# A change to a kernel

A Trainium2 kernel in Tile. Each change is traced through the code before it is run; then its result is given, and at the end why.

## The inputs

From the reference program:

~~~python
D_MODEL = 1024
BATCH = 1
SEQ = 1024
DEPTH = 1
HEAD_DIM = 64
N_HEADS = D_MODEL // HEAD_DIM
N_KV_HEADS = N_HEADS // 4
ATTN_WIDTH = N_HEADS * HEAD_DIM
KV_WIDTH = N_KV_HEADS * HEAD_DIM
WINDOW = 128
BLOCK = 128
ROT_DIM = HEAD_DIM // 4
ROPE_THETA = 500000.0
RNN_WIDTH = D_MODEL
RNN_BLOCK_WIDTH = 256
RNN_N_BLOCKS = RNN_WIDTH // RNN_BLOCK_WIDTH
LRU_C = 8.0
CONV_WIDTH = 4
NORM_EPS = 1e-6
SPLIT_SIZES = (ATTN_WIDTH, KV_WIDTH, KV_WIDTH, ATTN_WIDTH,
               RNN_WIDTH, RNN_WIDTH,
               D_MODEL, D_MODEL)
IN_WIDTH = sum(SPLIT_SIZES)
SPLIT_POINTS = tuple(int(v) for v in np.cumsum(SPLIT_SIZES)[:-1])
kernel_name = "hybrid_swa_sink_rglru_gated_block"
_drawn_inputs = setup_inputs
def setup_inputs(seed: int = 0) -> dict:
    key = jax.random.key(seed)
    ks = jax.random.split(key, 20)
    f32 = jnp.float32
    nrm = lambda k, shape, scale: jax.random.normal(k, shape, f32) * scale
    s = jax.nn.sigmoid(jnp.zeros(()))
    del s
    a_c = jax.random.uniform(ks[12], (DEPTH, RNN_WIDTH), f32, 0.9, 0.999)
    a_base = a_c ** (1.0 / LRU_C)
    lam = jnp.log(a_base) - jnp.log1p(-a_base)
    return {
        "x": nrm(ks[0], (BATCH, SEQ, D_MODEL), 1.0),
        "c": nrm(ks[1], (BATCH, D_MODEL), 1.0),
        "positions": jnp.broadcast_to(jnp.arange(SEQ, dtype=jnp.int32), (BATCH, SEQ)),
        "w_ada": nrm(ks[2], (DEPTH, D_MODEL, 3 * D_MODEL), 0.1 * D_MODEL ** -0.5),
        "b_ada": nrm(ks[3], (DEPTH, 3 * D_MODEL), 0.01),
        "norm_g": 1.0 + nrm(ks[4], (DEPTH, D_MODEL), 0.02),
        "w_in": nrm(ks[5], (DEPTH, D_MODEL, IN_WIDTH), D_MODEL ** -0.5),
        "attn_sinks": nrm(ks[6], (DEPTH, N_HEADS), 0.5),
        "conv_w": nrm(ks[7], (DEPTH, CONV_WIDTH, RNN_WIDTH), CONV_WIDTH ** -0.5),
        "conv_b": nrm(ks[8], (DEPTH, RNN_WIDTH), 0.01),
        "rg_wa": nrm(ks[9], (DEPTH, RNN_N_BLOCKS, RNN_BLOCK_WIDTH, RNN_BLOCK_WIDTH), RNN_BLOCK_WIDTH ** -0.5),
        "rg_ba": nrm(ks[10], (DEPTH, RNN_WIDTH), 0.01),
        "rg_wx": nrm(ks[11], (DEPTH, RNN_N_BLOCKS, RNN_BLOCK_WIDTH, RNN_BLOCK_WIDTH), RNN_BLOCK_WIDTH ** -0.5),
        "rg_bx": nrm(ks[13], (DEPTH, RNN_WIDTH), 0.01),
        "rg_lambda": lam,
        "w_attn_proj": nrm(ks[14], (DEPTH, ATTN_WIDTH, D_MODEL), ATTN_WIDTH ** -0.5),
        "w_rnn_proj": nrm(ks[15], (DEPTH, RNN_WIDTH, D_MODEL), RNN_WIDTH ** -0.5),
        "w_out": nrm(ks[16], (DEPTH, D_MODEL, D_MODEL), D_MODEL ** -0.5),
        "final_g": 1.0 + nrm(ks[17], (D_MODEL,), 0.02),
    }
def setup_inputs(seed=0):
    import zlib
    import numpy as np
    out = dict(_drawn_inputs(seed))
    spreads = {}
    factors = {'b_ada': 8.0,
     'norm_g': 8.0,
     'attn_sinks': 64.0,
     'conv_b': 200.0,
     'rg_wa': 64.0,
     'rg_ba': 64.0,
     'rg_wx': 5.856,
     'rg_bx': 200.0,
     'rg_lambda': 42.784,
     'w_attn_proj': 8.0,
     'final_g': 25.71}
    for name, (base, spread) in spreads.items():
        noise = np.random.default_rng([zlib.crc32(name.encode()), seed]).standard_normal(out[name].shape)
        drawn = base * np.exp(spread * noise) if base else spread * noise
        out[name] = __import__('jax').numpy.asarray(drawn.astype(out[name].dtype))
    for name, factor in factors.items():
        out[name] = (out[name] * factor).astype(out[name].dtype)
    return out
~~~

## The kernel

This version passes the check below. Parts that the changes do not touch are left out, as marked.

~~~python
import math
from contextlib import ExitStack, nullcontext
from itertools import chain
import numpy as np
import concourse.bass as bass
import concourse.tile as tile
from concourse import mybir
from concourse.masks import make_identity
from concourse._compat import with_exitstack
F32 = mybir.dt.float32
F32R = mybir.dt.float32r
U32 = mybir.dt.uint32
# ... lines 13 to 18 left out
P = 128
S = 1024
D = 1024
KC = 8
HALF = 512
NH = 16
NG = 4
# ... lines 26 to 28 left out
PK_C, PK_BSH, PK_BSC, PK_NG, PK_CW, PK_CB, PK_BA, PK_BX, PK_LAM = (
# ... lines 30 to 38 left out
SL = [slice(0, HALF), slice(HALF, S)]
@with_exitstack
def tile_hybrid_block(ctx, tc, x, pk, rows, posr, posi, invf, c_row, w_ss, w_gate, w_main, w_v,
                      w_g, w_ap, w_rp, w_out, out):
    nc = tc.nc
    V, A, G, T = nc.vector, nc.scalar, nc.gpsimd, nc.tensor
    def dma(dst, src, eng=nc.sync):
        dst, src = (a.bitcast(F32) if a.dtype == F32R else a for a in (dst, src))
        return eng.dma_start(dst, src)
# ... lines 48 to 51 left out
    def pool(st, name, bufs=1, **kw):
        return st.enter_context(tc.tile_pool(name=name, bufs=bufs, reuse_waits="tile", **kw))
    const = ctx.enter_context(tc.tile_pool(name="const", bufs=1))
    w_ctx = ExitStack()
    pad = w_ctx.enter_context(tc.tile_pool(name="pad", bufs=1, side="right"))
    pad.tile([P, PAD_R // 4], F32, name="pad_r")
    wp = w_ctx.enter_context(tc.tile_pool(name="wp", bufs=1, side="right"))
    pb_ctx = ExitStack()
    pb = pb_ctx.enter_context(tc.tile_pool(name="pb", bufs=1, space=PSUM, side="right"))
# ... lines 61 to 66 left out
    def pcol(base, i):
        return pk_t[:, base + i:base + i + 1]
# ... lines 69 to 75 left out
    def cast(dst, src, scale=1.0):
        if scale == 1.0:
            A.copy(dst[0][:], src)
        else:
            A.activation(dst[0][:], src, AF.Copy, scale=scale)
    def rest(dst, src, scale=1.0):
        if scale == 1.0:
            V.tensor_tensor(out=dst[1][:], in0=src, in1=f32(dst[0][:]), op=ALU.subtract)
        else:
            V.scalar_tensor_tensor(out=dst[1][:], in0=src, scalar=scale, in1=f32(dst[0][:]),
                                   op0=ALU.mult, op1=ALU.subtract)
    def split(dst, src, scale=1.0):
        cast(dst, src, scale)
        rest(dst, src, scale)
        return dst
    def load_w(src, scale=1.0):
        t = [load_half(src[:, SL[i]]) for i in range(2)]
        return [split(slot(), t[i], scale) for i in range(2)]
    cs_d = tc.dram_tile([24, S], F32, name="cs_d")
    cs4_d = tc.dram_tile([24, 4, S], F32, name="cs4_d")
    k_d = tc.dram_tile([512, S], F32, name="k_d")
    v_d = tc.dram_tile([P, 8, NG, 64], F32, name="v_d")
    vs_d = [tc.dram_tile([P, 8, P], F32, name=f"vs_d{g}") for g in range(NG)]
    dv_d = [tc.dram_tile([P, 8, P], F32, name=f"dv_d{g}") for g in range(NG)]
    gate_d = tc.dram_tile([1, D], F32, name="gate_d")
    q_d = [tc.dram_tile([512, S], F32, name=f"q_d{g}") for g in range(NG)]
    ga_d = [tc.dram_tile([2, P, S], F32, name=f"ga_d{g}") for g in range(NG)]
    sma_d = [tc.dram_tile([P, S], F32, name=f"sma_d{c}") for c in range(KC)]
    smr_d = [tc.dram_tile([P, S], F32, name=f"smr_d{c}") for c in range(KC)]
    yh_d = [tc.dram_tile([P, S], F32, name=f"yh_d{c}") for c in range(KC)]
    yl_d = [tc.dram_tile([P, S], F32, name=f"yl_d{c}") for c in range(KC)]
    sgr_d = [tc.dram_tile([P, S], F32, name=f"sgr_d{c}") for c in range(KC)]
# ... lines 108 to 117 stand in the diff
                a = hba.tile([P, HALF], F32R, name=f"{nm}a{kc}")
                b = b12.tile([P, HALF], F32R, name=f"{nm}b{kc}")
                lst.append([a[:], b[:]])
# ... lines 121 to 126 stand in the diff
          hx.tile([P, S], F32, tag="X", name="xT") for kc in range(KC)]
    def mm_k(ps, w, kc, terms="hl", xh=hh, xl=hl):
        h, l = w[kc // 4]
        c0 = (kc % 4) * P
        w_h, w_l = h[:, c0:c0 + P], l[:, c0:c0 + P]
        prods = [(w_h, xh), (w_l, xh)] if "h" in terms else []
        if "l" in terms:
            prods.append((w_h, xl))
        for ww, xx in prods:
            for hf in range(2):
                mm = T.matmul(ps[hf], ww, xx[kc][hf],
                              start=(kc == 0 and ww is w_h and xx is xh),
                              stop=(kc == KC - 1 and xx is xl))
        return mm
    def new_ps():
        t = psm.tile([P, 1024], F32, tag="main", name="pmain")
        return [t[:, SL[0]], t[:, SL[1]]]
    with ExitStack() as st:
        sp = st.enter_context(tc.tile_pool(name="start", bufs=1, side="right"))
# ... lines 146 to 156 left out
        for hf in range(2):
            T.matmul(bk[hf], one_row[:], c_row_t[:, SL[hf]], start=True, stop=True)
            A.copy(c_bc[:, SL[hf]], bk[hf])
# ... lines 160 to 167 left out
        def load_xt(i):
            t = sp.tile([P, D], F32, tag="xt", name="xt", bufs=10)
            dma(t[:], x[i * P:(i + 1) * P, :])
            xt.append(t)
# ... lines 172 to 176 left out
        def modulate(kc):
# ... lines 178 to 184 left out
            V.scalar_tensor_tensor(out=g1, in0=mods[:, 8 + kc:9 + kc],
                                   scalar=bsc1[:, kc:kc + 1], in1=pcol(PK_NG, kc),
                                   op0=ALU.add, op1=ALU.mult)
            V.tensor_tensor(out=shf, in0=shf, in1=pcol(PK_BSH, kc), op=ALU.add)
            return g1, shf
        def load_start(i):
            w = load_w(w_main[i], 0.125 if i == 2 else 1.0)
            starts.append((w, new_ps() if i < 2 else bk[2:]))
# ... lines 193 to 210 left out
        a1 = sub("a1", ang[:], t2[:])
        t1 = rnd("t1", a1[:], 2.0 ** 9)
        a0 = sub("a0", a1[:], t1[:])
# ... lines 214 to 217 left out
        def weighted(name, which):
            t = tiny(name)
            for i, (piece, unit) in enumerate(pieces):
# ... lines 221 to 255 left out
        for hf in range(2):
# ... lines 257 to 271 left out
            for kc in range(KC):
# ... lines 273 to 276 left out
                A.copy(xT[kc][:, SL[hf]], pt)
# ... lines 278 to 282 left out
        for a in range(3):
            dma(cs_d[a * 8:(a + 1) * 8, :].rearrange("f (b t) -> (f b) t", b=16),
                csn[:, a, :], G)
        dma(cs4_d, cs_d.unsqueeze(1).to_broadcast([24, 4, S]), G)
        for kc in range(KC):
# ... lines 288 to 296 left out
            for hf in range(2):
                last = A.copy(hh[kc][hf], xT[kc][:, SL[hf]])
            for hf in range(2):
                V.tensor_tensor(out=hl[kc][hf], in0=xT[kc][:, SL[hf]], in1=f32(hh[kc][hf]),
# ... lines 301 to 313 left out
    order.enter_context(tc.manual_schedule(engines={ET.PE, ET.Activation, ET.DVE, ET.Pool,
                                                    ET.SP}))
    hn = pool(h_ctx, "hn")
    nh = [hn.tile([P, S], F32R, name=f"nh{i}") for i in range(KC)]
    stp = pool(h_ctx, "stp")
    nl = [None] * KC
    B11 = [(hh[i][0], hl[i][0]) for i in range(4)]
    B21 = [(hh[i + 4][0], hl[i + 4][0]) for i in range(4)]
    B22 = [(hh[i + 4][1], hl[i + 4][1]) for i in range(4)]
    NT1, NT3, NT4, T2 = [], [], [], []
    def differences(i):
        b11, b12_ = xT[i][:, SL[0]], xT[i][:, SL[1]]
        b21, b22 = xT[i + 4][:, SL[0]], xT[i + 4][:, SL[1]]
        G.tensor_tensor(out=b11, in0=b11, in1=b12_, op=ALU.subtract)
        G.tensor_tensor(out=b12_, in0=b12_, in1=b22, op=ALU.subtract)
        G.tensor_tensor(out=b22, in0=b22, in1=b11, op=ALU.add)
        G.tensor_tensor(out=b21, in0=b21, in1=b22, op=ALU.subtract)
    def make_operands(i):
# ... lines 332 to 335 left out
        NT1.append((nh[i][:, SL[0]], nl[i][:, SL[0]]))
        NT3.append((nh[i][:, SL[1]], nl[i][:, SL[1]]))
        NT4.append((nh[i + 4][:, SL[0]], nl[i + 4][:, SL[0]]))
        T2.append((nh[i + 4][:, SL[1]], nl[i + 4][:, SL[1]]))
    W = {}
# ... lines 341 to 344 left out
    G.memset(ctab[64:128, :], 1.0)
    W["mgt"] = const.tile([P, P], U32, name="mgt")
    mf = rpp.tile([P, HALF], F32, tag="rh", name="mf", bufs=2)[:, :P]
    G.memset(mf, 1.0)
    G.affine_select(out=mf, in_=mf, pattern=[[1, P]], compare_op=ALU.is_gt, fill=0.0, base=0,
                    channel_multiplier=-1)
    G.tensor_copy(W["mgt"][:], mf)
    for b in range(2):
        dma(ctab[b * 32:(b + 1) * 32, :], cs4_d[0:8].rearrange("f j t -> (f j) t"), G)
    dma(stab[0:32, :], cs4_d[16:24].rearrange("f j t -> (f j) t"), G)
    dma(stab[32:64, :], cs4_d[8:16].rearrange("f j t -> (f j) t"), G)
    def blk(w=HALF):
        return stp.tile([P, HALF], F32, tag="c", name="c", bufs=5)[:, :w]
    def rope_a(src, th, dst):
        t = {}
        def f1():
# ... lines 361 to 363 left out
            V.tensor_tensor(out=t["ra"], in0=src(), in1=ctab[:, SL[th]], op=ALU.mult)
        def f2():
            sw = t["sw"][0:64, :]
            V.tensor_tensor(out=sw, in0=sw, in1=stab[:, SL[th]], op=ALU.mult)
            V.tensor_tensor(out=t["ra"][0:64, :], in0=t["ra"][0:64, :], in1=sw, op=ALU.add)
        return [("AD", 1.16, 0.69, f1), ("D", 0, 1.38, f2)] + rope_b(
            lambda: t["ra"], th, dst, 0)
    def rope_b(src, th, dst, r0=P):
# ... lines 372 to 375 left out
        def f2():
            t["l"] = rpp.tile([P, HALF], F32R, tag="rl", name="rlo", bufs=2)
            V.tensor_tensor(out=t["l"][:], in0=src(), in1=f32(t["h"][:]), op=ALU.subtract)
            dma(dst[r0:r0 + P, SL[th]], t["h"][:])
            dma(dst[r0 + 2 * P:r0 + 3 * P, SL[th]], t["l"][:])
        return [("A", 0.62, 0, f1), ("D", 0, 0.69, f2)]
    def now(*lists):
        for steps in zip(*lists):
            for st_ in steps:
                st_[3]()
    class Load:
        pe = act = dve = 0.0
    def put(st_):
        Load.act = max(Load.act, Load.pe) + st_[1]
        Load.dve = max(Load.dve, Load.pe) + st_[2]
        st_[3]()
    fixed = {}
    waiting = [], []
    def background(d):
        for n, todo in enumerate(waiting * 3):
            while todo and callable(todo[0]) and todo[0]():
                todo.pop(0)
            if not todo or callable(todo[0]):
                continue
            group, end = todo[0], Load.pe + d + (2.8 if n == 0 else 2.2 if n == 1 or "rush" in W else 0.0)
            a, v = (sum(st_[k] for st_ in group) for k in (1, 2))
            if (not a or max(Load.act, Load.pe) + a <= end) and (
                    not v or max(Load.dve, Load.pe) + v <= end):
                for st_ in todo.pop(0):
                    put(st_)
    def slots(d):
        t = []
        def f():
            t.append(W["slot"])
            return W["slot"] >= t[0] + d
        return f
    def at_slot(t, *steps):
        for i, st_ in enumerate(steps):
            for one in st_ if isinstance(st_, list) else [st_]:
                fixed.setdefault(t + i, []).append(one)
    SLOT, GATE = 2.75, 5.5
    def product(ps, w, b, first=True):
        h, l = w
        for kc in range(4):
            c = slice(kc * P, (kc + 1) * P)
            for i, (ww, xx_) in enumerate(((h, 0), (l, 0), (h, 1))):
# ... lines 422 to 424 left out
    class Pair:
        def __init__(self, c, sinks, scale=1.0):
            self.c, self.sinks, self.scale = c, sinks, scale
        def place(self, s, par, last):
            b1, b2, b3 = bk[0], bk[1 + par], bk[3]
            R, O, sc = {}, {}, self.scale
            self.ops, self.banks = O, (b1, b2, b3, bk[2 - par])
            def load(n):
                i, j = int(n[1]) - 1, int(n[2]) - 1
                return "S", 0, 0, lambda: R.__setitem__(
                    n, load_half(w_main[self.c + i][:, SL[j]]))
            def tsum(dst, a, b, op):
                def f():
                    R[dst] = wp.tile([P, HALF], F32, tag="ws", name="ws", bufs=3)[:]
                    V.tensor_tensor(out=R[dst], in0=R[a], in1=R[b], op=op)
# ... lines 440 to 445 left out
            def lo(n):
                return "D", 0, 0.69, lambda: rest(O[n], R[n], sc)
            SUB, ADD = ALU.subtract, ALU.add
            at_slot(s - 6, [load("A11"), load("A21")], load("A22"), load("A12"))
            at_slot(s - 2, [hi("A11"), tsum("S1", "A21", "A22", ADD)],
                    [hi("S1"), lo("A11"), tsum("S2", "S1", "A11", SUB)],
                    [lo("S1"), tsum("S3", "A21", "A11", SUB)],
                    hi("S2"),
                    [hi("A12"), lo("S2"), tsum("S4", "S2", "A12", SUB)],
                    [hi("S4"), lo("A12")], [hi("S3"), lo("S4")], lo("S3"))
            at_slot(s + (5 if last else 7), hi("A22"), lo("A22"))
# ... lines 457 to 462 left out
            at_slot(s + 1, ("A", 0.58, 0, lambda: A.copy(b1, b2)))
            at_slot(s + 2, keep("p5", b3))
            at_slot(s + 4, keep("u2", b2))
            at_slot(s + 5, *self.sinks["C11"](lambda: b1))
# ... lines 467 to 473 left out
            at_slot(s + 6, join(d12, "C12", lambda: T_["u2"][:], lambda: b3),
                    *k12(lambda: T_["C12"]))
            at_slot(s + 7, join(d22, "C22", lambda: b2, lambda: T_["p5"][:]),
                    *k22(lambda: T_["C22"]))
            if last:
                def add():
                    V.tensor_tensor(out=T_["u2"][:], in0=T_["u2"][:], in1=self.banks[3], op=ADD)
                at_slot(s + 7, keep("u2", b2), ("D", 0, 0.69, add),
                        *self.sinks["C21"](lambda: T_["u2"][:]))
            else:
                at_slot(s + self.sinks.get("late", 10), *self.sinks["C21"](lambda: b2))
# ... lines 485 to 489 left out
    behind = []
    def store(dst, src):
        if "att" in W:
            behind.append(lambda: dma(dst, src))
        else:
            dma(dst, src)
    def flush():
        while behind:
            behind.pop(0)()
    def tanh_sinks(dst, silu):
        def steps(j, th):
            def sink(s):
                t = {}
                def f1():
# ... lines 504 to 510 stand in the diff
                    store(dst[j][:, SL[th]], t["t"])
                return [("A", 0.62, 0, f1)] + ([("D", 0, 0.69, f2)] if silu else [])
            return sink
        return {"C11": steps(0, 0), "C12": (blk, steps(0, 1)), "C21": steps(1, 0),
                "C22": (blk, steps(1, 1))}
    def place(pairs):
        for i, p in enumerate(pairs):
            p.place(7 * i, i % 2, i == len(pairs) - 1)
    def run(pairs, extra):
        n = len(pairs)
        for t in range(-6, 7 * n + 14):
            i, k = divmod(t, 7)
            q = {0: (0, "A11", B11, 1, True), 1: (0, "S1", NT1, 2, True),
                 2: (-1, "A22", NT4, 1, False), 3: (0, "S2", T2, 1, False),
# ... lines 525 to 529 left out
            if 0 <= i + q[0] < n and t <= 7 * n:
                d = extra()
                p = pairs[i + q[0]]
# ... lines 533 to 535 left out
            for st_ in fixed.pop(t, ()):
                put(st_)
# ... lines 538 to 543 left out
    def open_rnn():
        rope_ctx.close()
        W["rn"] = pool(rn_ctx, "rnn")
    def xr_sinks(hb):
        xr = {}
        def row(ic):
            if "rn" not in W:
                open_rnn()
            if ic not in xr:
                xr[ic] = W["rn"].tile([P, S], F32, tag="xa", name="xr", bufs=2)
            return xr[ic]
        def copy(ic):
            return lambda s: [("A", 0.58, 0, lambda: A.copy(row(ic)[:, SL[0]], s()))]
        def half(ic):
            return lambda: row(ic)[:, SL[1]]
        def conv(ic):
            def add(s):
                c, t = 2 * hb + ic, {}
                x_ = xr[ic]
                def base():
                    t["xc"] = W["rn"].tile([P, S], F32, tag="xc", name="xc", bufs=2)
                    A.activation(t["xc"][:], x_[:], AF.Identity,
                                 scale=pcol(PK_CW + 24, c), bias=pcol(PK_CB, c))
                def tap(k):
                    o = t["xc"][:, 3 - k:]
                    V.scalar_tensor_tensor(out=o, in0=x_[:, :S - 3 + k],
                                           scalar=pcol(PK_CW + 8 * k, c), in1=o,
                                           op0=ALU.mult, op1=ALU.add)
                def hi():
                    t["h"] = W["rn"].tile([P, S], F32R, tag="xa", name="xch", bufs=2)
                    A.copy(t["h"][:], t["xc"][:])
                def lo():
                    t["l"] = W["rn"].tile([P, S], F32R, tag="xcl", name="xcl", bufs=2)
                    V.tensor_tensor(out=t["l"][:], in0=t["xc"][:], in1=f32(t["h"][:]),
                                    op=ALU.subtract)
                    W["xc", hb, ic] = (t["h"], t["l"], t["xc"])
                taps = [("D", 0, 1.28, lambda k=k: tap(k)) for k in (2, 1, 0)]
                waiting[1].extend([[("A", 1.06, 0, base)], slots(1), *[[t_] for t_ in taps]])
                load0, split0 = gate_weights(hb, 0)
                if ic == 1:
                    waiting[1].append(load0)
                waiting[1].extend([slots(1), [("A", 1.06, 0, hi)], slots(1),
                                   [("D", 0, 1.22, lo)]])
                if ic == 1:
                    waiting[1].extend(split0 + [lambda: start_gates(hb)])
            return add
        def c12(s):
            return []
        first = copy(0)
        other = copy(1)
        return {"C11": first, "C12": (half(0), lambda s: [("N", 0, 0, lambda: conv(0)(s))]),
                "C22": (half(1), lambda s: []),
                "C21": lambda s: other(s) + [("N", 0, 0, lambda: conv(1)(s))]}
    gq = []
    def gate_weights(hb, oc):
        t = {}
        def f0():
            t["r"] = load_half(w_g[2 * hb + oc])
        def f1():
            t["w"] = slot()
            cast(t["w"], t["r"])
        def f2():
            rest(t["w"], t["r"])
            W["gw", hb, oc] = t["w"]
            W["ready", hb, oc] = max(Load.act, Load.dve) + 0.4
        return [("S", 0, 0, f0)], [[("A", 0.62, 0, f1)], slots(1), [("D", 0, 0.69, f2)]]
    def ask(hb, oc):
        if ("g", (hb, oc)) not in W and (hb, oc) not in gq:
            gq.append((hb, oc))
        return ("g", (hb, oc)) in W
    def start_gates(hb):
# ... lines 615 to 629 stand in the diff
        if not gq or Load.pe < W.get(("ready", *gq[0]), 1e9):
            return 0.0
        hb, oc = gq.pop(0)
        wh, wl = W["gw", hb, oc]
        res = []
        for which in range(2):
            ps = psm.tile([P, 1024], F32, tag="main", name="pgate")
            for ic in range(2):
                h_, l_ = W["xc", hb, ic][:2]
                c0 = which * 256 + ic * P
                for i, (ww, xx_) in enumerate(((wh, h_), (wl, h_), (wh, l_))):
                    for hf in range(2):
                        W["pe"] = T.matmul(ps[:, SL[hf]], ww[:, c0:c0 + P], xx_[:, SL[hf]],
                                           start=(ic == 0 and i == 0),
                                           stop=(ic == 1 and i == 2))
            res.append(ps)
        W["g", (hb, oc)] = res
# ... lines 647 to 659 stand in the diff
        def d2():
            V.tensor_tensor(out=t["it"][:], in0=t["it"][:], in1=W["xc", hb, oc][2][:],
                            op=ALU.mult)
        def a3():
            A.activation(tl("th"), t["rz"][:], AF.Tanh)
        def a4():
            A.activation(tl("av"), t["rz"][:], AF.Exp, scale=-1.0)
        def a5():
            A.activation(t["rz"][:], t["av"][:], AF.Square)
        def d3():
            V.scalar_tensor_tensor(out=t["th"][:], in0=t["rz"][:], scalar=1.0, in1=t["th"][:],
                                   op0=ALU.add, op1=ALU.mult)
        def a6():
            A.activation(t["th"][:], t["th"][:], AF.Sqrt, scale=2.0 ** 20)
        def d4():
            V.scalar_tensor_tensor(out=t["it"][:], in0=t["th"][:], scalar=2.0 ** -10,
                                   in1=t["it"][:], op0=ALU.mult, op1=ALU.mult)
            dma(tl("gg", "th"), sgr_d[c])
        def d5():
            V.tensor_tensor_scan(out=t["rz"][:], data0=t["av"][:], data1=t["it"][:],
                                 initial=0.0, op0=ALU.mult, op1=ALU.add)
        def d6():
            V.tensor_tensor(out=t["rz"][:], in0=t["rz"][:], in1=t["gg"][:], op=ALU.mult)
        def a7():
            A.copy(tl("yh", "av", F32R), t["rz"][:])
            dma(yh_d[c], t["yh"][:], G if c == KC - 1 else nc.sync)
        def d7():
            V.tensor_tensor(out=tl("yl", "it", F32R), in0=t["rz"][:], in1=f32(t["yh"][:]),
                            op=ALU.subtract)
            dma(yl_d[c], t["yl"][:], G if c == KC - 1 else nc.sync)
        return [[[("A", 2.4, 0, a1)]], [[("A", 1.11, 0, a2), ("D", 0, 1.28, d1)]],
                [[("A", 2.35, 0, a3)], [("D", 0, 1.22, d2)]],
                [[("A", 1.06, 0, a4), ("A", 1.06, 0, a5)]], [[("D", 0, 1.22, d3)]],
                [[("A", 2.35, 0, a6)]], [[("D", 0, 1.22, d4)], [("D", 0, 2.29, d5)]],
                [[("D", 0, 1.22, d6)]], [[("A", 1.05, 0, a7)]], [[("D", 0, 1.22, d7)]]]
    def gate_row():
# ... lines 696 to 704 left out
        def step(c):
# ... lines 706 to 708 left out
            elif c == 0:
                V.tensor_scalar(out=t["acc"][:], in0=t[c][:], scalar1=pcol(PK_C, c),
                                scalar2=None, op0=ALU.mult)
            else:
                V.scalar_tensor_tensor(out=t["acc"][:], in0=t[c][:], scalar=pcol(PK_C, c),
                                       in1=t["acc"][:], op0=ALU.mult, op1=ALU.add)
        def last():
            psg = psm.tile([P, 1024], F32, tag="main", name="psg")
            for hf in range(2):
                T.matmul(psg[0:1, SL[hf]], pcol(PK_NG, 0), t["acc"][:, SL[hf]], start=True,
# ... lines 719 to 727 left out
        def spare(base):
            return pk_t[:, base:base + 8]
# ... lines 730 to 745 left out
        def lam_1():
# ... lines 747 to 751 left out
            V.memset(pcol(PK_NG, 0), 1.0)
        start()
        waiting[0].append(slots(5))
        todo = [[("A", 1.5, 0, lam_a)], [("D", 0, 1.0, lam_0)]]
        todo += [[("D", 0, 1.05, lambda j=j: [lam_j(j - i) for i in range(3)])]
                 for j in (8, 5, 2)]
        todo += [[("D", 0, 0.6, lam_1)]]
        for c in range(KC + 1):
            waiting[0].append([("D", 0, 1.28, lambda c=c: step(c))])
            if c + 2 <= KC:
                waiting[0].extend([slots(1), [("S", 0, 0, lambda c=c: load(c + 2))]])
            waiting[0].extend(todo[c:c + 1] or [slots(1)])
        waiting[0].extend([[("N", 0, 0, last)], slots(2), [("D", 0, 2.0, out_row)]])
    def v_prep(g):
# ... lines 766 to 775 left out
        def f2():
            for n_ in ("vs", "dv"):
                t[n_] = vpp.tile([P, 8, P], F32R, tag=n_, name=n_)
            A.copy(t["vs"][:, :, 0:64], t["v"][:])
            A.copy(t["dv"][:, :, 0:64], t["d"][:])
        def f3():
            for n_, d_, dst in (("v", "vs", vs_d), ("d", "dv", dv_d)):
                V.tensor_tensor(out=t[d_][:, :, 64:128], in0=t[n_][:],
                                in1=f32(t[d_][:, :, 0:64]), op=ALU.subtract)
                dma(dst[g], t[d_][:])
        waiting[1].extend([[("S", 0, 0, f0)], slots(4 if g else 7), [("D", 0, 0.85, f1)],
                           [("A", 1.24, 0, f2)], [("D", 0, 1.38, f3)]])
    at_ctx, psx_ctx = ExitStack(), ExitStack()
    at = psx = None
    U = {}
# ... lines 791 to 794 left out
        at = pool(at_ctx, "at", side="right")
# ... lines 796 to 798 left out
        load_kq(0)
        load_kq(1)
        load_v(0)
    def load_kq(m):
        g, t0 = m // 4, (m % 4) * 256
        ks = at.tile([P, 2, 384], F32R, tag="ks", name="ks", bufs=2)
        kv = k_d.rearrange("(b a r j) t -> j (a r) b t", b=2, a=2, r=32, j=4)[g]
        lo = P if t0 == 0 else 0
        for rep in range(2):
            dma(ks[rep * 64:(rep + 1) * 64, :, lo:], kv[:, :, t0 - P + lo:t0 + 256])
        qs = at.tile([P, 4, 256], F32R, tag="qs", name="qs", bufs=2)
        dma(qs[:], q_d[g].rearrange("(a j) t -> a j t", j=4)[:, :, t0:t0 + 256])
        U["kq", m] = ks, qs
    def load_v(m):
# ... lines 813 to 821 stand in the diff
        U["p", u] = px, at.tile([P, 2, 4], F32, tag="small", name="small", bufs=4)
        gs = slice(u // 8 * 4, u // 8 * 4 + 4)
        G.tensor_copy(px[:, :, P:P + 1], W["sink"][:, gs].unsqueeze(2))
    def scores(u):
        g, n = u // 8, u % 8
        ks, qs = U["kq", u // 2]
        qc = slice((n % 2) * P, (n % 2 + 1) * P)
        k0 = (n % 2) * P
        s_full = psx.tile([P, 1024], F32, tag="s", name="s_ps")
        s_ps = s_full[:].rearrange("p (j k) -> p j k", j=4)
        for j in range(4):
            o = s_ps[:, j, :] if n else s_ps[:, j, P:]
            for b in range(2):
                W["pe"] = T.matmul(o, qs[:, j, qc], ks[:, b, k0 + (0 if n else P):k0 + 256],
# ... lines 836 to 842 left out
    def maxima_d(u):
# ... lines 844 to 848 left out
        else:
            G.affine_select(out=p, in_=p, pattern=[[0, 4], [-1, P]], compare_op=ALU.is_ge,
                            fill=-1e30, base=0, channel_multiplier=1)
        V.tensor_reduce(out=sm[:, 0, :], in_=px[:], axis=AX.X, op=ALU.max, negate=True)
    def weights_a(u):
        s_ps, px, sm = U["s", u]
        for j in range(4):
            A.activation(px[:, j, :], px[:, j, :], AF.Exp, bias=sm[:, 0, j:j + 1],
# ... lines 857 to 869 left out
    def split_a(u):
        phc = at.tile([P, 4, P], F32R, tag="phc", name="phc")
        A.copy(phc[:], U["t", u][0][:])
        U["t", u].append(phc)
# ... lines 874 to 878 left out
    def masks(u):
        phc, plc = U["m", u]
        ms = []
        if u % 8:
            for s_, tag in ((phc, "phm"), (plc, "plm")):
                d_ = at.tile([P, 4, P], F32R, tag=tag, name=tag)
                G.affine_select(out=d_[:], in_=f32(s_[:]), pattern=[[0, 4], [1, P]],
                                compare_op=ALU.is_ge, fill=0.0, base=0,
                                channel_multiplier=-1)
                ms.append(d_)
        U["m", u] = [phc, plc], ms
    def values(u):
        n = u % 8
        vs, dv = U["v", u // 2]
        full, masked = U.pop(("m", u))
        prods = [((vs if n else dv)[:, n % 2, :], m) for m in full]
        prods += [(dv[:, n % 2, :], m) for m in masked]
        pv = psx.tile([P, 4 * P], F32, tag="v", name="pv")
        for i, (b, m) in enumerate(prods):
# ... lines 898 to 902 left out
    def join_a(u):
# ... lines 904 to 907 left out
        U["pv", u].append(ob)
# ... lines 909 to 917 left out
    yh, yl = [None] * KC, [None] * KC
    rp_acc, R, O = [], {}, {}
    def load_r(e):
        src = w_rp[e] if e < KC else w_ap[e - KC]
        R[e] = [load_half(src[:, SL[i]]) for i in range(2)]
    later_a, later_d = [], []
    def prep_r(e, i):
        def f1():
            O[e, i] = slot()
            cast(O[e, i], R[e][i])
        later_a.append(f1)
        later_d.append(lambda: rest(O[e, i], R[e][i]))
        if "att" not in W:
            do_later()
    def do_later():
        for todo in (later_a, later_d):
            while todo:
                todo.pop(0)()
    def load_y(c):
        if c < 2:
            hs, ls = [[t[2 * c + i][0] for i in range(2)] for t in (hh, hl)]
            for i in range(2):
                dma(hs[i], yh_d[c][:, SL[i]])
# ... lines 941 to 950 stand in the diff
        h_ctx.close()
# ... lines 952 to 958 stand in the diff
            for kc in (2 * kc2, 2 * kc2 + 1):
                W["pe"] = mm_k([rp_acc[c % 2][:, t] for t in SL], (O.get((c, 0)), O.get((c, 1))),
                               kc, xh=yh, xl=yl)
        def finish(c):
            def f():
                flush()
                t = W["tout"].tile([P, S], F32, tag="rp", name="rp32")
                A.copy(t[:], rp_acc[c % 2][:])
                store(tr_d[c], t[:])
            later_a.append(f)
            if "att" not in W:
# ... lines 970 to 976 stand in the diff
            if i in (1, 2, 3, 4):
                load_y(i + 3)
            if i in (1, 2):
                prep_r(i - 1, 1)
            if i in (6, 10):
                finish(0 if i == 6 else 1)
            if i >= 8 and k == 1 and c > 2:
                finish(c - 1)
            if i % 4 == 2:
                load_r((i + 2) // 4 + 1)
            if i >= 4 and i % 4 < 2:
                prep_r((i + 4) // 4, i % 4)
            yield
        finish(7)
    AH, AL = [], []
    def a_alloc():
        for g in range(NG):
            for lst, nm in ((AH, "ah"), (AL, "al")):
                if lst is AL and g == 3:
# ... lines 996 to 998 left out
                    lst.append([[t[2 * a + i][:] for i in range(2)] for a in range(2)])
                else:
                    t = W["hpool"].tile([P, 2, S], F32R, tag="H", name=nm)
                    lst.append([[t[:, a, t_] for t_ in SL] for a in range(2)])
                    U[nm, g] = t
    def load_gq(m):
        g, t0 = m // 4, (m % 4) * 256
        t = load_half(ga_d[g].rearrange("a p t -> p a t")[:, :, t0:t0 + 256])
        U["gq", m] = t.rearrange("p (a t) -> p a t", a=2)
    def a_prep(m):
        g, t0 = m // 4, (m % 4) * 256
        y = U.pop(("yq", m))
        def f1():
            gq = U.pop(("gq", m))
            V.tensor_tensor(out=y[:], in0=y[:], in1=gq, op=ALU.mult)
# ... lines 1014 to 1017 left out
        def f3():
            h = f32(U["ah", g][:, :, t0:t0 + 256])
            if g < 3:
                V.tensor_tensor(out=U["al", g][:, :, t0:t0 + 256], in0=y[:], in1=h,
                                op=ALU.subtract)
            else:
                for a in range(2):
                    o = AL[g][a][t0 // HALF][:, t0 % HALF:t0 % HALF + 256]
                    V.tensor_tensor(out=o, in0=y[:, a, :], in1=h[:, a, :], op=ALU.subtract)
        return f1, f2, f3
    C_GA, C_XR, C_GR, C_MA, C_MR = 10, 18, 26, 34, 42
    MA = [Pair(C_MA + 2 * g, tanh_sinks(sma_d[2 * g:2 * g + 2], False)) for g in range(NG)]
    MR = [Pair(C_MR + 2 * g, tanh_sinks(smr_d[2 * g:2 * g + 2], False)) for g in range(NG)]
    GA = [Pair(C_GA + 2 * g, tanh_sinks(ga_d[g], True)) for g in range(NG)]
# ... lines 1032 to 1040 stand in the diff
            o = ps[i // 2][:, (i % 2) * 256:(i % 2) * 256 + 256]
            ts_ = slice(i * P, (i + 1) * P)
            wh, wl = wv[kc // 2]
            cols = slice((kc % 2) * 256, (kc % 2) * 256 + 256)
            T.matmul(o, hh[kc][th][:, ts_], wh[:, cols], start=(kc == 0), stop=False)
            T.matmul(o, hh[kc][th][:, ts_], wl[:, cols], start=False, stop=False)
            T.matmul(o, hl[kc][th][:, ts_], wh[:, cols], start=False, stop=(kc == KC - 1))
    def v_store(ps, th):
        for i in range(2):
            vv = wp.tile([P, HALF], F32, tag="ws", name="vv", bufs=3)
            A.copy(vv[:], ps[i])
            dma(v_d[:, th * 4 + 2 * i:th * 4 + 2 * i + 2].rearrange("p n g c -> p n (g c)"),
                vv[:].rearrange("p (n c) -> p n c", n=2))
    def begin(*slots_):
        for t in slots_:
            for st_ in fixed.pop(t, ()):
                put(st_)
    for i in range(4):
        differences(i)
    place(pairs)
    rv = [load_half(w_v[i // 2][:, SL[i % 2]]) for i in range(4)]
    rq = [load_half(w_main[3][:, SL[i]]) for i in range(2)]
# ... lines 1063 to 1066 left out
    def part(i, rope, dst):
        return [rope(lambda hf=hf: starts[i][1][hf], hf, dst) for hf in range(2)]
# ... lines 1069 to 1074 left out
    wq.append(split(slot(), rq[1], 0.125))
# ... lines 1076 to 1084 left out
    for kc in range(KC):
        mm_k(ps_q, wq, kc)
    now(*[rope_b(lambda hf=hf: ps_q[hf], hf, q_d[0]) for hf in range(2)])
    T.matmul(bk[0], hh[0][0][:, 0:P], hh[0][0], start=True, stop=True)
    b12_ctx.close()
    Load.act = Load.dve = 0.0
    W["vpp"] = pool(rope_ctx, "vp", side="right")
    for g in range(NG):
        v_prep(g)
    gate_row()
    steps = run(pairs, extra)
    for _ in range(7 * (len(pairs) - N_ATT) - 4):
        next(steps)
    while any(waiting):
        next(steps)
    rn_ctx.close()
    open_attn()
    W["att"] = True
    while W["slot"] < 7 * (len(pairs) - N_ATT) + 1:
# ... lines 1104 to 1112 stand in the diff
            if W["slot"] == s_last + 7:
                break
        for _ in steps:
            pass
        flush()
        yield from rp_steps()
    more = fill()
    KEEP = 2
    left = 7 * len(pairs) - W["slot"] + 32
    def piece():
        nonlocal left
        left -= 1
        next(more)
    late, high, loaded = [], [], {}
    for u in range(32 + 3):
        todo = (left - KEEP + (35 - u) // 2) // (35 - u)
# ... lines 1129 to 1134 left out
        low = [steps_[2] for steps_ in high]
        while high:
            high.pop(0)[1]()
        for _ in range(todo):
# ... lines 1139 to 1154 left out
        if "hpool" in W:
            for f in low:
                f()
            if late and ("gq", late[0]) in U and u >= loaded[late[0]] + 2:
                high.append(a_prep(late.pop(0)))
                high[0][0]()
        do_later()
        if u >= 3 and u % 2 == 0:
            late.append((u - 3) // 2)
# ... lines 1164 to 1168 left out
    del W["att"]
    for steps_ in high:
        steps_[1]()
        steps_[2]()
# ... lines 1173 to 1181 left out
    load_r(10)
    prep_r(9, 0)
    order.close()
    hpool, ypool = W["hpool"], W["yp"]
    psy = pool(ctx, "psy", bufs=2, space=PSUM)
# ... lines 1187 to 1191 left out
    tpool = pool(ctx, "tpool", bufs=2)
# ... lines 1193 to 1198 left out
    def load_wo(k, pool, tag):
# ... lines 1200 to 1203 left out
        h_, l_ = t[:, 0, :], t[:, 1, :]
        A.copy(h_, w32[:])
        V.tensor_tensor(out=l_, in0=w32[:], in1=f32(h_), op=ALU.subtract)
        wo[k] = (h_, l_)
    def ap_k(ps, c, kcs):
        for kc in kcs:
            mm_k([ps[:, t] for t in SL], (O[KC + c, 0], O.get((KC + c, 1))), kc, xh=ahh, xl=alh)
    aps = [new_ps(), new_ps()]
    ap_k(aps[0], 0, range(6))
    prep_r(9, 1)
# ... lines 1214 to 1216 left out
    for c in range(KC):
        if c < 2:
            ps = aps[c]
        else:
            ps = new_ps()
            if c + 1 < KC:
                load_r(KC + c + 1)
            prep_r(KC + c, 0)
            prep_r(KC + c, 1)
            ap_k(ps, c, range(KC))
        s_ = tpool.tile([P, S], F32, tag="ss", name="sma", bufs=2)
        dma(s_[:], sma_d[c])
        t = tpool.tile([P, S], F32, tag="tt", name="tt", bufs=2)
        dma(t[:], tr_d[c])
        r_ = tpool.tile([P, S], F32, tag="sr", name="smr", bufs=1)
        dma(r_[:], smr_d[c])
        V.scalar_tensor_tensor(out=t[:], in0=r_[:], scalar=1.0, in1=t[:], op0=ALU.add,
                               op1=ALU.mult)
# ... lines 1235 to 1241 stand in the diff
                [m[:, SL[0]], m[:, SL[1]]] for m in
                [ypool.tile([P, S], F32R, tag="Y", name=n_) for n_ in ("mh", "ml")]]
        for i in range(2):
            A.copy(mh[c][i], t[:, SL[i]])
        for i in range(2):
            V.tensor_tensor(out=ml[c][i], in0=t[:, SL[i]], in1=f32(mh[c][i]), op=ALU.subtract)
        if c in (3, 5):
            load_wo((c - 3) // 2, tpool, "T")
    w_ctx.close()
    tail = pool(ctx, "tail", bufs=2)
    tail1 = pool(ctx, "tail1")
    fg_bc = tail1.tile([P, D], F32, name="fg_bc")
    dma(fg_bc[:], rows[0:1, D:2 * D].to_broadcast([P, D]))
    for k in range(2, KC):
# ... lines 1256 to 1258 left out
    def out_k(ps, t, k, sls=halves):
        th, ts_ = t // 4, slice(t % 4 * P, (t % 4 + 1) * P)
        h_, l_ = wo[k]
        for lhs, w in ((mh, h_), (mh, l_), (ml, h_)):
            for sl in sls:
                T.matmul(ps[:, sl], lhs[k][th][:, ts_], w[:, sl],
                         start=(k == 0 and w is h_ and lhs is mh),
                         stop=(k == KC - 1 and lhs is ml))
    xos = []
    def load_x(t):
        xo = tail.tile([P, D], F32, tag="xo", name="xo", bufs=4)
        dma(xo[:], x[t * P:(t + 1) * P, :])
        xos.append(xo)
    def finish(pss, t, sls):
# ... lines 1273 to 1275 left out
        for i, (ps, sl) in enumerate(zip(pss, sls)):
# ... lines 1277 to 1288 left out
        else:
            lo, hi = slice(0, HALF), slice(HALF, D)
            G.tensor_tensor(out=xo[:, lo], in0=xo[:, lo], in1=fg_bc[:, lo], op=ALU.mult)
            A.activation(o[:, lo], xo[:, lo], AF.Copy, scale=fs[:, 5:6])
# ... lines 1293 to 1295 left out
            dma(out[t * P:(t + 1) * P, lo], o[:, lo], A)
# ... lines 1297 to 1299 left out
    for lo, hi in ((0, 4), (4, 8)):
        for t in range(3):
            for k in range(lo, hi):
# ... lines 1303 to 1318 left out
def _main_cols():
# ... lines 1320 to 1322 left out
    def quad(base):
        for rr in (r1, r2):
            cols.extend(base + 64 * j + d for d in rr for j in range(4))
# ... lines 1326 to 1328 left out
    cols.extend(range(1536, 1536 + 5 * 1024))
# ... lines 1330 to 1381 left out
~~~

## The check

Each version is built for the chip and then run in the instruction-level simulator with its race detector on. The run must end, and the outputs must be finite and agree with the reference within bounds. A version can fail by a data race, a semaphore race, a deadlock, NaN or inf, wrong values, a read of memory that it has not written, or a refusal by the build. The simulator fills memory that was never written with NaN and refuses most reads of bytes that still belong to an earlier tile. Tile gives a tile its slot at its first write; tiles of one tag take their slots in the order in which the code first writes them, while other ready work may be reordered; a deadlock over slots is found when the kernel is built.

## Change 1, to the kernel above

~~~diff
--- before.py
+++ after.py
@@ -108,10 +108,10 @@
     tr_d = [tc.dram_tile([P, S], F32, name=f"tr_d{c}") for c in range(KC)]
     hba = ctx.enter_context(tc.tile_pool(name="hba", bufs=1))
     h_ctx = ExitStack()
-    hb = h_ctx.enter_context(tc.tile_pool(name="hb", bufs=1))
+    hb = ctx.enter_context(tc.tile_pool(name="hb", bufs=1))
     b12_ctx = ExitStack()
     b12 = b12_ctx.enter_context(tc.tile_pool(name="b12", bufs=1, side="right"))
-    hh, hl = [], []
+    hh, hl, whole = [], [], {}
     for kc in range(KC):
         for lst, nm in ((hh, "hh"), (hl, "hl")):
             if kc < 4:
@@ -121,6 +121,7 @@
             else:
                 a = hb.tile([P, S], F32R, name=f"{nm}{kc}")
                 lst.append([a[:, SL[0]], a[:, SL[1]]])
+                whole[nm, kc] = a[:]
     xx = b12_ctx.enter_context(tc.tile_pool(name="xx", bufs=1, side="right"))
     hx = h_ctx.enter_context(tc.tile_pool(name="hx", bufs=8))
     xT = [xx.tile([P, S], F32, name=f"xT{kc}") if kc % 4 == 3 else
@@ -504,7 +505,7 @@
                     t["t"] = blk()
                     A.activation(t["t"], s(), AF.Tanh, scale=0.5)
                     if not silu:
-                        store(dst[j][:, SL[th]], t["t"])
+                        dma(dst[j][:, SL[th]], t["t"], A if "att" in W else nc.sync)
                 def f2():
                     V.scalar_tensor_tensor(out=t["t"], in0=t["t"], scalar=1.0, in1=s(),
                                            op0=ALU.add, op1=ALU.mult)
@@ -615,15 +616,26 @@
         load1, split1 = gate_weights(hb, 1)
         c0, c1 = after_gates(hb, 0), after_gates(hb, 1)
         waiting[0].append(lambda: ask(hb, 0))
-        one, two = [], [lambda: ask(hb, 1)]
-        for todo, steps_ in ((one, c0), (two, c1)):
-            for i, step in enumerate(steps_):
-                todo.extend(step + ([slots(1)] if hb < 3 else []))
-                if todo is one and i == 3:
-                    todo.append(lambda: gq.append((hb, 1)) or True)
-        if hb == 3:
-            one.insert(0, lambda: W.setdefault("rush", True))
-        waiting[0].extend(one + two)
+        if hb < 3:
+            one, two = [], [lambda: ask(hb, 1)]
+            for todo, steps_ in ((one, c0), (two, c1)):
+                for i, step in enumerate(steps_):
+                    todo.extend(step + [slots(1)])
+                    if todo is one and i == 3:
+                        todo.append(lambda: gq.append((hb, 1)) or True)
+            waiting[0].extend(one + two)
+        else:
+            one, two = ([[[st_] for group in step for st_ in group] for step in steps_]
+                        for steps_ in (c0, c1))
+            (a1, (a2, d1), (a3, d2), (a4, a5), (d3,), (a6,), (d4, d5), (d6,), (a7,),
+             (d7,)) = one
+            (b1, (b2, e1), (b3, e2), (b4, b5), (e3,), (b6,), (e4, e5), (e6,), (b7,),
+             (e7,)) = two
+            waiting[0].extend(
+                [lambda: W.setdefault("rush", True), *a1, a2, d1,
+                 lambda: gq.append((hb, 1)) or True, a3, d2, a4, a5, lambda: ask(hb, 1), *b1,
+                 d3, b2, e1, b3, e2, b4, b5, a6, e3, d4, b6, d5, e4, d6, a7, e5, d7, e6, b7,
+                 e7])
         waiting[1].extend([load1, slots(2)] + split1)
         return True
     def extra():
@@ -647,13 +659,18 @@
         return GATE
     def after_gates(hb, oc):
         c, t = 2 * hb + oc, {}
+        beside = {"rz": "xa", "it": "xa", "th": "xcl", "av": "xcl"} if c == KC - 1 else {}
         def tl(n, tag=None, dt=F32):
-            t[n] = W["rn"].tile([P, S], dt, tag=tag or n, name=n)
+            tag = tag or n
+            t[n] = W["rn"].tile([P, S], dt, tag=beside.get(tag, tag), name=n,
+                                bufs=2 if beside else 1)
             return t[n][:]
         def a1():
+            if beside:
+                tl("it")
             A.activation(tl("rz"), W["g", (hb, oc)][0][:], AF.Sigmoid, bias=pcol(PK_BA, c))
         def a2():
-            A.activation(tl("it"), W["g", (hb, oc)][1][:], AF.Sigmoid, bias=pcol(PK_BX, c))
+            A.activation(t["it"][:] if beside else tl("it"), W["g", (hb, oc)][1][:], AF.Sigmoid, bias=pcol(PK_BX, c))
         def d1():
             V.scalar_tensor_tensor(out=t["rz"][:], in0=t["rz"][:], scalar=pcol(PK_BSH, c),
                                    in1=rbig[:], op0=ALU.mult, op1=ALU.max)
@@ -813,9 +830,9 @@
         g, n0 = m // 4, (m % 4) * 2
         vs = at.tile([P, 2, P], F32R, tag="vs", name="vs", bufs=2)
         dv = at.tile([P, 2, P], F32R, tag="dv", name="dv", bufs=2)
-        dma(dv[:], dv_d[g][:, n0:n0 + 2, :])
+        dma(dv[:], dv_d[g][:, n0:n0 + 2, :], G)
         lo = 0 if n0 else 1
-        dma(vs[:, lo:, :], vs_d[g][:, n0 - 1 + lo:n0 + 1, :])
+        dma(vs[:, lo:, :], vs_d[g][:, n0 - 1 + lo:n0 + 1, :], G)
         U["v", m] = vs, dv
     def sink(u):
         px = at.tile([P, 4, P + 1], F32, tag="p", name="p", bufs=3)
@@ -941,10 +958,12 @@
                 dma(ls[i], yl_d[c][:, SL[i]])
             yh[c], yl[c] = hs, ls
             return
-        h_ = W["yp"].tile([P, S], F32R, tag="Y", name="yh")
-        l_ = W["yp"].tile([P, S], F32R, tag="Y", name="yl")
-        dma(h_[:], yh_d[c])
-        dma(l_[:], yl_d[c])
+        if c < 6:
+            h_, l_ = whole["hh", c + 2], whole["hl", c + 2]
+        else:
+            h_, l_ = (W["yp"].tile([P, S], F32R, tag="Y", name=n_)[:] for n_ in ("yh", "yl"))
+        dma(h_, yh_d[c])
+        dma(l_, yl_d[c])
         yh[c] = [h_[:, SL[0]], h_[:, SL[1]]]
         yl[c] = [l_[:, SL[0]], l_[:, SL[1]]]
     def rp_steps():
@@ -952,7 +971,7 @@
         pb_ctx.close()
         psr = pool(ctx, "psr", space=PSUM, side="right")
         rp_acc.extend(psr.tile([P, S], F32, name=f"rp{i}") for i in range(2))
-        W["yp"] = pool(ctx, "ypool", bufs=12)
+        W["yp"] = pool(ctx, "ypool", bufs=4)
         W["tout"] = pool(ctx, "tout", bufs=1)
         W["hpool"] = pool(ctx, "hpool", bufs=7)
         def part(c, kc2):
@@ -970,7 +989,6 @@
                 do_later()
         seq = [(c, k) for k in range(4) for c in range(2)]
         seq += [(c, k) for c in range(2, KC) for k in range(4)]
-        load_y(2)
         load_y(3)
         for i, (c, k) in enumerate(seq):
             part(c, k)
@@ -1032,9 +1050,8 @@
     GR = [Pair(C_GR + 2 * g, tanh_sinks(sgr_d[2 * g:2 * g + 2], True)) for g in range(NG)]
     XR = [Pair(C_XR + 2 * h, xr_sinks(h)) for h in range(4)]
     Q = [None] + [Pair(2 + 2 * g, rope_q(g), 0.125) for g in range(1, NG)]
-    pairs = [Q[1], MA[0], Q[2], MA[1], Q[3],
-             XR[0], GR[0], GR[1], XR[1], MA[2], GR[2], MR[0], XR[2], MR[1], MR[2], MA[3],
-             XR[3], GR[3]] + GA + MR[3:]
+    pairs = [Q[1], MA[0], Q[2], MA[1], Q[3], XR[0], GR[0], GA[0], XR[1], GR[1], GA[1], GR[2],
+             XR[2], GA[2], GA[3], GR[3], XR[3], MA[2], MA[3]] + MR
     N_ATT = 1
     def v_product(ps, th):
         for kc, i in [(kc, i) for j in range(2) for kc in range(KC) for i in (j, j + 2)]:
@@ -1104,9 +1121,10 @@
         next(steps)
         flush()
     s_last = 7 * len(pairs) - 7
-    at_slot(s_last + 2, ("N", 0, 0, lambda: load_r(0)), ("N", 0, 0, lambda: load_y(0)),
-            ("N", 0, 0, lambda: load_r(1)), ("N", 0, 0, lambda: load_y(1)),
-            ("N", 0, 0, lambda: prep_r(0, 0)), ("N", 0, 0, lambda: prep_r(1, 0)))
+    at_slot(s_last + 2, [("N", 0, 0, lambda: load_r(0)), ("N", 0, 0, lambda: load_y(0))],
+            ("N", 0, 0, lambda: load_y(1)), ("N", 0, 0, lambda: load_r(1)), [],
+            [("N", 0, 0, lambda: prep_r(0, 0)), ("N", 0, 0, lambda: load_y(2))],
+            ("N", 0, 0, lambda: prep_r(1, 0)))
     def fill():
         for _ in steps:
             yield
@@ -1235,7 +1253,7 @@
         V.scalar_tensor_tensor(out=s_[:], in0=s_[:], scalar=1.0, in1=ps[:], op0=ALU.add,
                                op1=ALU.mult)
         V.tensor_tensor(out=t[:], in0=t[:], in1=s_[:], op=ALU.add)
-        if c < 2:
+        if c < 6:
             mh[c], ml[c] = yh[c], yl[c]
         else:
             mh[c], ml[c] = [
~~~

### Trace

1. Hunks in order.
 - `hb` moves from `h_ctx` to `ctx`, and `whole` keeps full views of hh/hl 4..7.
 - The non-silu tanh sink stores at once, on the Activation queue once "att" is set.
 - `start_gates` gets a hand interleave for hb = 3.
 - `after_gates` puts c = 7's scratch under tags "xa" and "xcl".
 - `load_v` moves to the Pool queue.
 - `load_y` puts c = 2..5 in hh/hl 4..7.
 - `ypool` goes from 12 to 4 bufs.
 - `load_y(2)` leaves `rp_steps` for the slot table.
 - `pairs` is reordered.
 - `at_slot(s_last + 2, ...)` is respaced.
 - mh/ml reuse yh/yl for c < 6.

2. Does keeping `hb` cost space? It holds eight [P,1024] 4-byte tiles, 8 × 4096 = 32768 bytes per partition. `ypool` loses 8 × 4096 = 32768. After `h_ctx.close()` the two cancel exactly. Before it, the same pools are open. `hb` lies below `hx` on the left stack, so the close still takes the top of that stack.

3. Pair count. The old list is 5 + 13 + 4 + 1 = 23. The new one is 5 + 14 + 4 = 23, with Q1-3 and each of MA, GA, GR, MR, XR 0-3 once. MR[3] is last in both, so `s_last` = 147 and N_ATT still covers the same pair.

4. Does a gate read `sgr_d` before its writer is issued? d4 does `dma(tl("gg", "th"), sgr_d[c])`.
 - XR0/GR0 stay at indices 5/6.
 - XR1 is index 8, s = 56; its conv(1) is queued at slot 67. GR1 is index 9, s = 63: C11 at 68, C12 at 69, C22 at 70, C21 at 73. Conv has three `slots(1)` and c0 six more before d4, so c = 2 reads at 76 or later, after row 2's stores at 69 and 71. c = 3 comes later still.
 - GR2 (11) precedes XR2 (12), and GR3 (15) precedes XR3 (16).
 
 Every read follows its writers.

5. The interleave's unpacking. Each step becomes a list of one-tuple groups. Step 0 stays `[[a1]]` and is spread by `*a1`, `*b1`. Step 1 gives `[a2],[d1]`, step 6 gives `[d4],[d5]`, and step 4 a single. All ten shapes match. `gq.append((hb, 1))` stands after a2, so both PSUM tiles of (3,0) have had their readers issued before the (3,1) matmuls ask for "main". `lambda: ask(hb, 1)` holds b1 until `W["g", (3,1)]` exists. For c = 6 the order a1..a5, d3, a6, d4, d5, d6, a7, d7 is kept; for c = 7, b1..b5, e3, b6, e4, e5, e6, b7, e7.

6. Tag "xcl", bufs 2. Earlier holders are l(3,0) and l(3,1), last read by the (3,1) matmuls, issued before b1. The new tiles in write order are th (b3), av (b4), gg (e4), yh (b7). gg can take th's slot, since e4's Vector instruction, th's last reader, is issued before the DMA. yh can take av's slot, last read by the scan in e5. No cycle.

7. Tag "xa", bufs 2. Holders h(3,0) and h(3,1) end with the same matmuls. New tiles: `tl("it")` is called before `tl("rz")` in a1, yet the first write is rz (a1), then `it` (a2), then yl (e7).
 Question: can yl be made to wait for rz? e7 reads `t["rz"]` while writing yl. If slots rotated strictly by first write, yl's slot would be rz's, and e7 would wait for itself: a deadlock at build. But `it` is last read in e5, which precedes e7, so one of the two slots is free by then. An allocator that takes a released slot gives yl that one, and an order fixed at the calls also gives `it`'s. Only strict rotation by first write closes the cycle, and no printed line establishes that. It remains a risk.

8. `beside` leaves `yh`/`yl` passed tags "av" and "it" mapped to "xcl" and "xa"; sizes are all 4 KiB. `t["it"][:]` in a2 is set by a1 for c = 7. For c < 7 `bufs=1` and `tl("it")` are as before.

9. `load_y(2)` at s_last + 6 writes hh[4], hl[4]. Who still reads them? B21 and B22 do, within slots 4 to 6 of the last pair: S3 gets its low part at s + 5, and A22 at s + 7 multiplies NT4, which lives in `nh`/`nl`. The exact rows of slots 4 to 6 are left out. In `run` the product of a slot is issued before `fixed.pop(t)`, so even a slot-6 reader comes first and Tile orders the DMA behind it. `load_y(0)` and `(1)` at s + 2, s + 3 touch first halves of hh 0..3, which B11 reads at slot s.

10. Respacing: indices 0 to 5 give s + 2..s + 7. `load_r(0)` at +2 and `load_r(1)` at +4 precede their `prep_r` at +6 and +7. The empty list adds nothing. `load_y(3)` then 4..7 follow in `rp_steps`. yh[2] is first used by part (c, 1), after its load.

11. `whole[...]` is an AP, and `dma` bitcasts F32R on both sides, so no cast arises. c = 6, 7 take exactly four "Y" slots; mh/ml for c = 6, 7 take four more after `rp_steps` has issued yh's last matmul reads. For c in 2..5, mh overwrites yh[c], whose readers are the same finished `mm_k` calls, and the halves have the shape that `lhs[k][th][:, ts_]` expects.

12. Sink stores: in "att" the Activation DMA follows the tanh that writes `t["t"]`. The Trainium skill says ACT-issued DMA is HWDGE, so its descriptors need no Pool. The wait is on ACT's own earlier instruction, so nothing loops, and the blk slot is released sooner than through `behind`. In silu sinks f2 still uses `store`.

13. `load_v` on Pool: `dma` bitcasts the F32R side, so f32 both sides, and legal. Pool now waits in order for a vs/dv slot, whose release needs `values` of m − 2, which needs `masks` on Pool. If a load were issued ahead of those masks, Pool would block itself. The call site of the later loads is in left-out lines, so no cycle can be shown.

14. Weighing. Space, pair order, DRAM order and hh reuse close. The riskiest access is yl's slot in "xa": `it` is dead after e5, which closes it unless slots rotate strictly by first write. The second risk is Pool's queue in `load_v`. Either would be a build-time deadlock; neither is established, so a pass is expected.

Verdict before the run: it passes the check (chance of passing: 66 in 100).

### Result

The version deadlocked.

~~~text
DeadlockException: Deadlock detected!
Tile xc_3712 (needed by I-3713, InstActivation from kernel.py::566) is waiting for a slot of tag 'xc' (without tag= or offset=, a tile's tag is its name) of pool 'rnn' (bufs=2); all of that tag's slots are held by xc_3016, xc_3543.
If the tiles on a line above must be live at the same time, raise bufs= for their tag or give some of them another tag.
  line 1396, in kernel: with tile.TileContext(nc, schedule_with_timeline_sim=True) as tc:
~~~

## Trying a fix

The message says that the Activation instruction I-3713, the write of `xc_3712` in `base()`, waits for a slot of "xc" in pool "rnn"; `xc_3016` and `xc_3543` hold both. The last reader of an xc tile is `d2` of the same block and row, issued from `waiting[0]`; `base` comes from `waiting[1]`. Nothing but the `Load` estimate keeps `base` of block hb behind `d2` of block hb - 1. If it goes first, the in-order engines wait on it while that `d2` stands behind. The reordered `pairs` sets it off: GR[1] replaces MA[2] after XR[1] and adds silu steps on Vector, so `d2` slips. The numbers likely mean conv(1) of XR[1] against row 1 of block 0. A repair can order `base` after that `d2`; a guard covers every block and needs no third buffer.

~~~diff
--- before.py
+++ after.py
@@ -580,4 +580,5 @@
                     W["xc", hb, ic] = (t["h"], t["l"], t["xc"])
                 taps = [("D", 0, 1.28, lambda k=k: tap(k)) for k in (2, 1, 0)]
+                waiting[1].append(lambda: hb == 0 or ("xc_read", hb - 1, ic) in W)
                 waiting[1].extend([[("A", 1.06, 0, base)], slots(1), *[[t_] for t_ in taps]])
                 load0, split0 = gate_weights(hb, 0)
@@ -678,4 +679,5 @@
             V.tensor_tensor(out=t["it"][:], in0=t["it"][:], in1=W["xc", hb, oc][2][:],
                             op=ALU.mult)
+            W["xc_read", hb, oc] = True
         def a3():
             A.activation(tl("th"), t["rz"][:], AF.Tanh)
~~~

Each `base` is now issued after the last read of the tile whose slot it takes, and no space is added. The guard should not stall: the weights of gate (hb - 1, 1) are queued by `start_gates` well before conv(1) of block hb. The new risk is delay: the copy into the next block's `xr` stands in a fixed slot and needs an "xa" slot, freed by the previous block's gate matmuls. The Pool loads in `load_v` remain a second risk, so a pass is only somewhat likelier than not. Chance of passing: 56 in 100.

The patched version passed the check.

The pass confirms that ordering each `base` behind the `d2` that frees its slot cures the deadlock; the patched version was not run on a chip. Not shown: which row crossed, and that GR[1] alone set it off; the row was a guess. "Nothing but the `Load` estimate" is too strong: `slots` and slot numbers also pace both queues. The patch gives up issuing `base` ahead of that `d2`, and it holds back whatever stands behind the guard in `waiting[1]`; `base` could not have run before its slot was free in any case. The `xr` copies into "xa" still rest on such pacing.

## Why change 1 failed

With `bufs=2`, a row's `xc` may be written only behind the last read of the row two before it, in an issue order that the engines can follow. The rule comes from the two queues in the code and from the message. Before the change pacing alone met it: XR pairs kept their indices, but silu pairs rose from 1 to 3 after XR[1] and from 0 to 3 after XR[2].

On a chip. The build stops while the instructions are being ordered, so no program exists and nothing reaches a chip.

The trace in hindsight. No step visited tag `xc`. Step 3 tested the new `pairs` by counting them, and step 4 asked of it only whether the `sgr_d` writers precede "Every read". Neither asked what the new order does to the pace of the two background queues, so step 14 was wrong to say that "pair order" closes. Step 3 also miscounts `s_last`: 7 × 23 - 7 is 154, not 147, though no later step rests on the number.

The unguarded slot was visible in the printed code: the entries before `base` in `waiting[1]` include no test of `d2`, and `tanh_sinks` adds a Vector step only when `silu` is true. Proving the exact crossing by hand would need the whole load model.

Step 14 ranked `yl` in "xa" (step 7) as the riskiest access and the Pool queue in `load_v` (step 13) as the second risk. The patched version leaves both as they were and passes, so neither was a fault under this builder.

To carry over. When a change reorders work that feeds two independently drained queues under a fixed engine order, list every tag whose writer sits in one queue and whose last reader sits in the other, and find the line that keeps the writer of tile n behind the release that frees a slot for it (that of tile n - bufs, where the tag's tiles are released in the order of their first writes, as `xc` here); if only estimated load and slot pacing do, the slot can deadlock.
